# A change to a kernel

A Trainium2 kernel in raw Bass. Each change is traced through the code before it is run; then its result is given, and at the end why.

## The inputs

From the reference program:

~~~python
D_MODEL = 1024
BATCH = 1
SEQ = 256
DEPTH = 2
HEAD_DIM = 64
MIX_WIDTH = D_MODEL
MOBA_HEADS = 6
MLSTM_HEADS = 4
SWA_Q_HEADS = 6
SWA_KV_HEADS = 2
MOBA_WIDTH = MOBA_HEADS * HEAD_DIM
MLSTM_WIDTH = MLSTM_HEADS * HEAD_DIM
SWA_Q_WIDTH = SWA_Q_HEADS * HEAD_DIM
SWA_KV_WIDTH = SWA_KV_HEADS * HEAD_DIM
MOBA_BLOCK = 256
MOBA_TOPK = 3
MOBA_Q_CHUNK = 64
MLSTM_CHUNK = 64
CONV_WIDTH = 4
SWA_WINDOW = 128
ROPE_THETA = 10000.0
D_FF = 4 * D_MODEL
NORM_EPS = 1e-6
IN_SPLITS = (MOBA_WIDTH, MOBA_WIDTH, MOBA_WIDTH, SWA_Q_WIDTH, SWA_KV_WIDTH, SWA_KV_WIDTH, 2 * MLSTM_WIDTH, MLSTM_WIDTH, MLSTM_WIDTH, MLSTM_HEADS, MLSTM_HEADS)
IN_WIDTH = sum(IN_SPLITS)
GRID_W = 64
CTX_LEN = 256
N_Q_HEADS = 8
N_KV_HEADS = 2
GQA_GROUP = N_Q_HEADS // N_KV_HEADS
ATTN_WIDTH = N_Q_HEADS * HEAD_DIM
KV_WIDTH = N_KV_HEADS * HEAD_DIM
CONV_GROUPS = 4
CONV_WIDTH_2 = CONV_GROUPS * 64
CONV_K = 3
FOURIER_GROUPS = 4
FOURIER_GROUP_DIM = 64
N_BRANCHES = 3
D_FF_2 = 4 * D_MODEL
Q_BLOCK = 128
def setup_inputs(seed=0):
    out = dict(first_inputs(seed))
    for name, value in second_inputs(seed + 1).items():
        if name != "x":
            out[name + "_2"] = value
    return out
def setup_inputs(seed=0):
    import zlib
    import numpy as np
    out = dict(_drawn_inputs(seed))
    spreads = {}
    factors = {'conv_b': 4.109,
     'igate_b': 41.654,
     'mlstm_norm': 4.577,
     'moba_q_norm': 8.0,
     'moba_k_norm': 8.0,
     'swa_q_norm': 8.0,
     'swa_k_norm': 8.0,
     'swa_sinks': 3.645,
     'ctx_2': 8.0,
     'c_ctx_2': 3.045,
     'b_mod_2': 4.688,
     'g_norm1_2': 4.441,
     'g_norm2_2': 3.526,
     'g_q_2': 8.0,
     'g_k_2': 8.0}
    for name, (base, spread) in spreads.items():
        noise = np.random.default_rng([zlib.crc32(name.encode()), seed]).standard_normal(out[name].shape)
        drawn = base * np.exp(spread * noise) if base else spread * noise
        out[name] = __import__('jax').numpy.asarray(drawn.astype(out[name].dtype))
    for name, factor in factors.items():
        out[name] = (out[name] * factor).astype(out[name].dtype)
    return out
~~~

## The kernel

This version passes the check below. Parts that the changes do not touch are left out, as marked.

~~~python
from contextlib import ExitStack
from itertools import islice
import numpy as np
import concourse.bass as bass
from concourse import mybir
F32 = mybir.dt.float32
F32R = mybir.dt.float32r
ALU = mybir.AluOpType
ACT = mybir.ActivationFunctionType
AX_X = mybir.AxisListType.X
P = 128
D = 1024
KT = D // P
S = 256
# ... lines 15 to 35 left out
RAW_N, HL_N = 6, 4
# ... lines 37 to 109 left out
NTH = {c: i for i, c in enumerate(SPLITS)}
# ... lines 111 to 122 left out
K_BD = K_CL + 4 * S
K_W = K_BD + 256
def shape_constants():
# ... lines 126 to 137 left out
    ang = np.arange(S, dtype=np.float32)[:, None] * inv[None, :]
    inv2 = (np.float32(10000.0) ** (-np.arange(16, dtype=np.float32) / np.float32(16))).astype(np.float32)
    rows = np.repeat(np.arange(S // 64, dtype=np.float32)[:, None] * inv2, 64, axis=0)
    cols = np.tile(np.arange(64, dtype=np.float32)[:, None] * inv2, (S // 64, 1))
# ... lines 142 to 147 left out
    k = np.arange(S)
    w = 2 * np.pi * ((k[:, None] * k[None, :]) % S) / S
    for f, fn in enumerate((np.cos, np.sin)):
        v = (fn(w) / 16.0).astype(np.float32).reshape(NT, P, S)
        for n in range(NT):
            t[:, K_CL + f * 2 * S + n * S:K_CL + f * 2 * S + (n + 1) * S] = v[n]
# ... lines 154 to 159 left out
def build(nc, a, out):
    with ExitStack() as ctx:
        at = [16512]
        def sb(name, shape, dt=F32, where=None):
            size = 4 * int(np.prod(shape[1:]))
            offset = at[0] if where is None else where
            if where is None:
                at[0] += (size + 31) // 32 * 32
            return nc.alloc_sbuf_tensor_at(name, shape, dt, offset=offset)
        def sem(name):
            return ctx.enter_context(nc.semaphore(name))
        at_raw = at[0]
        RAW = sb("RAW", [P, RAW_N, CW])
        HI = sb("HI", [P, HL_N, CW], F32R)
# ... lines 174 to 181 stand in the diff
        Z = sb("Z", [P, NT, ZW])
        QKT = sb("QKT", [P, NSL // 2, S])
        GN = sb("GN", [P, DEPTH, 4, DH])
        at[0] = at_z + 32768
        at_pm = at[0]
        PM = sb("PM", [P, 2, 512])
# ... lines 188 to 197 left out
        C32 = sb("C32", [P, KT, 32])
# ... lines 199 to 218 left out
        SCL = sb("SCL", [P, DEPTH, 2, KT, 2])
# ... lines 220 to 225 left out
        XP = sb("XP", [P, 4, S + 3])
        CV = sb("CV", [P, 4, S])
# ... lines 228 to 230 left out
        V65 = sb("V65", [P, NT, ML_H, DH + 1], F32, at_ah)
# ... lines 232 to 236 left out
        U2 = sb("U2", [P, 2, 512], F32, at_pm)
        RL = sb("RL", [P, 2, 512], F32, at_pt)
        DG = sb("DG", [P, NT, ML_H, P], F32, at_ptm)
        SG = sb("SG", [P, 4, S], F32, at_ptm)
        SO = sb("SO", [P, NT, ML_H * DH], F32, at_ptm)
        HIDH = sb("HIDH", [P, 2, 4, S], F32R, at_z)
        HIDL = sb("HIDL", [P, 2, 4, S], F32R, at_z + 8192)
# ... lines 244 to 246 left out
        A12 = sb("A12", [P, 2, 2, S], F32, at_yn)
        YT = sb("YT", [P, QH // 2, S], F32, at_yn + 4096)
        UB = sb("UB", [P, 3, 2, S], F32, at_pm)
# ... lines 250 to 257 left out
        QT2 = sb("QT2", [P, 4, S])
        KTB = sb("KTB", [P, 2, 2 * S])
# ... lines 260 to 262 left out
        CXP = sb("CXP", [P, 2, S + 2])
        YC = sb("YC", [P, 2, S])
        YF = sb("YF", [P, 2, S])
# ... lines 266 to 270 left out
        PS = ctx.enter_context(nc.psum_tensor("PS", [P, 8, 512], F32))
# ... lines 272 to 277 left out
        s_used = sem("chunk_used")
        s_gfree = sem("group_evacuated")
        s_ufree = sem("ubank_evacuated")
# ... lines 281 to 326 left out
        s_ms3 = sem("mlstm_scores")
        s_mp = sem("mlstm_probs")
        s_mt = sem("mlstm_transposed")
        s_mtc = sem("mlstm_transposed_copied")
        s_mo = sem("mlstm_output")
        s_h = sem("mlstm_h")
# ... lines 333 to 338 stand in the diff
        s_hl = sem("hidden_low")
        s_out = sem("result_written")
        s_ctx = sem("ctx_loaded")
        s_scl = sem("norm_scales")
        s_pad = sem("conv_pads")
        s_sq2 = sem("qk2_squares")
# ... lines 345 to 381 left out
        def mlp_chunks(up, down, l):
            for i in range(4):
                for j in (2 * i, 2 * i + 1):
                    for h in range(2):
                        yield tiled(up, l, 0, KT, 512 * j + 256 * h, 256), KT, 256
# ... lines 387 to 396 left out
        def chunks1(l):
            w = a["w_in"]
            yield from mod_chunks(LAYERS[l].m_in)
            yield tiled(w, l, 0, KT, C_GATE, 8), KT, 8
            for c in (C_LQK, C_LQK + 256):
                yield tiled(w, l, 0, KT, c, 256), KT, 256
            yield from halves(w, l, 0)
            for c in (512, C_LV + ML_H * DH):
                yield tiled(w, l, 0, KT, c, 256), KT, 256
            for c in (768, 1280):
                yield from halves(w, l, c)
            yield tiled(w, l, 0, KT, C_LV, 256), KT, 256
# ... lines 409 to 413 left out
        def chunk_words(c):
            return KT * 8 if c in NARROW else CW
        def chunks2(q):
            w, l = a["w_in_2"], q.layer
            if q.mini:
                yield tiled(w, l, 0, KT, B_K, 256), KT, 256
            yield from mod_chunks(q.m_in)
            for c in (0, 256, 512, B_F):
                yield tiled(w, l, 0, KT, c, 256), KT, 256
            yield from halves(w, l, B_Q)
            yield tiled(w, l, 0, KT, B_K, 256), KT, 256
# ... lines 425 to 433 left out
            for j in range(2):
                yield from halves(a["w_o_2"], l, 512 * j)
            chunks = mlp_chunks(a["w_ff1_2"], a["w_ff2_2"], l)
            yield next(chunks)
            yield from mod_chunks(q.m_mlp)
# ... lines 439 to 444 stand in the diff
            return norm_scale(e.q, 0, e.stream)
        def norm_scale(q, n, stream):
            return (lambda k: SCL[:, q.layer, n, k, stream:stream + 1],
                    lambda k: MOD[:, q.layer, M_SH[n] + k, stream:stream + 1])
        def pair_of(k):
# ... lines 450 to 454 left out
        def _(sp):
            sp.dma_start(X[:, :, :], a["x"][0].rearrange("(t p) d -> p t d", p=P)).then_inc(s_xin, 16)
            def load(c, src, kt, n):
                if c >= RAW_N:
                    sp.wait_ge(s_used, c - RAW_N + 1 + HL_N)
# ... lines 460 to 494 left out
        def _(pool):
# ... lines 496 to 507 left out
            nc.gpsimd.memset(CXP[:, :, S + 1:S + 2], 0.0).then_inc(s_pad, 1)
# ... lines 509 to 517 left out
        def _(act):
            def cast(dst, src):
                return nc.scalar.copy(dst, src)
            chain = [0]
            def link(ins):
                chain[0] += 1
                ins.then_inc(s_av, 1)
                act.wait_ge(s_av, chain[0])
# ... lines 526 to 540 left out
            def parameters():
                act.wait_ge(s_par, 1)
                cast(PAR[:, 0:120], PS[:, 6, 0:120])
                cast(PAR[:, 128:236], PS[:, 7, 0:108]).then_inc(s_parc, 1)
# ... lines 545 to 547 left out
            def split(c):
                act.wait_ge(s_raw[c % RAW_N], 16 * (c // RAW_N + 1))
                i = NTH[c]
                if i >= HL_N:
                    act.wait_ge(s_used, SPLITS[i - HL_N] + 1 + HL_N)
                n = chunk_words(c)
                cast(HI[:, i % HL_N, 0:n], RAW[:, c % RAW_N, 0:n]).then_inc(s_hi, 1)
# ... lines 555 to 569 left out
            def high(n, scale=None, shift=None, steps=range(4)):
                for s in steps:
                    act.wait_ge(s_tp, n + s - steps[0] + 1)
                    dst = AH[:, 2 * s:2 * s + 2, :].rearrange("p a n -> p (a n)")
                    if scale is None:
                        cast(dst, PS[:, 6 + s % 2, :]).then_inc(s_thi, 1)
# ... lines 576 to 585 left out
                    else:
                        link(last)
                        cast(dst, TMP[:, s % 2, :]).then_inc(s_thi, 1)
            def copy_group(pair, c, dst, n):
                act.wait_ge(s_used, c + 1 + HL_N)
                for t in range(NT):
                    last = cast(dst[:, t, :], PS[:, 2 * pair + t, 0:n])
# ... lines 593 to 596 left out
            def rows_out(m, banks):
                if m.here:
                    for j in range(m.groups):
                        act.wait_ge(s_used, m.at(2 * j + 1) + 1 + HL_N)
                        cast(ROWS[:, j, :], PS[:, banks[j], :]).then_inc(s_mrow, 1)
                    for j in range(2, m.n):
                        ahead(m.at(j))
            def mlp(q, c, u, late=NO_SLOT):
# ... lines 605 to 610 stand in the diff
                                act.wait_ge(s_ctx, 16)
                            sum_squares(CTX if e.stream else X)
                        if e and i == 3 and j == 5:
                            act.wait_ge(s_hl, 16 * q + 16)
                            act.wait_ge(s_scl, 2 * e.q.layer + 1)
                            high(e.t, *scaled_by(e), steps=(0, 1))
# ... lines 617 to 624 stand in the diff
                        if i == 0 and j == 0:
                            rows_out(late, (0,))
            for l in range(DEPTH):
                L = LAYERS[l]
                c0, g0, u0, t0, h0 = L.c_in, GR1 * l, UC1 * l, 3 * l, 12 * l
                if l == 0:
# ... lines 631 to 644 left out
                for k in range(9):
# ... lines 646 to 648 left out
                    if k in (1, 2):
                        act.wait_ge(s_used, c0 + k + 1 + HL_N)
                        j = k - 1
                        cast(XP[:, 2 * j:2 * j + 2, 3:3 + S],
                             PS[:, 4 + j, :].rearrange("p (a n) -> p a n", a=2)).then_inc(s_ufree, 1)
                    if k == 1:
                        act.wait_ge(s_ga, l + 1)
                        link(nc.scalar.activation(GT1[:, :, :], GT1[:, :, :], ACT.Exp))
# ... lines 657 to 677 left out
                def turned(j):
                    w = 512 if j < 5 else 256
                    act.wait_ge(s_qt, 6 * l + j + 1)
                    cast(QKT[:, 2 * j:2 * j + w // 256, :].rearrange("p a n -> p (a n)"),
                         PS[:, 6 + QT_BANK[j], 0:w]).then_inc(s_qtc, 1)
                def weights_turned(j):
                    act.wait_ge(s_mt, 3 * l + j + 1)
                    cast(PTM[:, j, :, :].rearrange("p a n -> p (a n)"), PS[:, 3, :]).then_inc(s_mtc, 1)
# ... lines 686 to 692 left out
                def heads_out(pair):
                    act.wait_ge(s_o, 6 * l + pair + 1 + 1)
                    col = 2 * DH * pair if pair < MOBA_H // 2 else 2 * DH * pair + DH * ML_H
                    for j in range(2):
                        last = cast(YN[:, :, col + DH * j:col + DH * j + DH],
                                    PS[:, 2, 128 * j:128 * j + 128].rearrange("p (t d) -> p t d", t=2))
                    last.then_inc(s_oe, 1)
                def rows_kept(j):
                    act.wait_ge(s_used, L.m_o.c + 2 * j + 2 + HL_N)
                    cast(ROWS4[:, j, :], PS[:, 3, :]).then_inc(s_mrow, 1)
# ... lines 703 to 719 left out
                cast(V65[:, :, :, DH:DH + 1], ONES[:, 0:NT * ML_H].rearrange("p (t h d) -> p t h d", t=NT, d=1))
                cast(V65[:, :, :, 0:DH],
# ... lines 722 to 725 left out
                cast(QK[:, :, NQK + 1, :], QK[:, :, NQK - 2, :]).then_inc(s_qsw, 1)
# ... lines 727 to 749 left out
                act.wait_ge(s_used, L.c_o + 2 + 1 + HL_N)
                high(4 * t0 + 8, gain, steps=(0, 1))
                ahead(L.c_o + 3)
                act.wait_ge(s_used, L.c_o + 3 + 1 + HL_N)
# ... lines 754 to 795 left out
            for q in PASSES:
# ... lines 797 to 812 left out
                def heads_out2(m):
                    act.wait_ge(s_o2, 8 * q.p + 2 * m + 2 + 1)
                    cast(YT[:, m, :], PS[:, 2, 0:S]).then_inc(s_oe2, 1)
# ... lines 816 to 829 left out
                if q.mini:
                    act.wait_ge(s_qk2, q.qk)
                    cast(QK2[:, :, 10, :], QK2[:, :, 9, :])
                    cast(QK2[:, :, 11, :], QK2[:, :, 8, :]).then_inc(s_qw2, 1)
                rows_out(q.m_in, q.mod_banks)
                qt0 = 3 * q.p + (1 if q.mini else 0)
                for k in range(19):
                    ahead(q.ck(k))
                    if MOD_K < k <= MOD_K + q.m_o.n and k % 2:
                        j = (k - MOD_K) // 2 - 1
                        act.wait_ge(s_used, q.m_o.at(2 * j + 1) + 1 + HL_N)
                        cast(ROWS[:, j % 2, :], PS[:, 3, :]).then_inc(s_mrow, 1)
                    if k == 18:
                        act.wait_ge(s_yc, q.p + 1)
                        act.wait_ge(s_fyc, q.p + 1)
                        act.wait_ge(s_used, q.ck(17) + 1 + HL_N)
                        cast(AH[:, 0:2, :], YC[:, :, :])
                        cast(AH[:, 2:4, :], YF[:, :, :]).then_inc(s_yh, 1)
                    if k == 0 and not q.mini:
                        act.wait_ge(s_gfree, q.g + 2)
                    if k < 3:
                        act.wait_ge(s_used, q.ck(k) + 1 + HL_N)
                        cast(UB[:, k, :, :].rearrange("p a n -> p (a n)"), PS[:, 4 + (q.u + k) % 2, :]).then_inc(s_ufree, 1)
# ... lines 853 to 868 left out
                    if k == 7:
                        act.wait_ge(s_fy, q.p + 1)
                        cast(YF[:, :, :].rearrange("p a n -> p (a n)"), PS[:, 6, :]).then_inc(s_fyc, 1)
                    if k == 10:
                        act.wait_ge(s_qk2, q.qk + 1)
                        cast(QK2[:, :, 10, :], QK2[:, :, 9, :])
                        cast(QK2[:, :, 11, :], QK2[:, :, 8, :]).then_inc(s_qw2, 1)
# ... lines 876 to 880 left out
                    if k >= 8 and k % 2 == 0:
                        j = k // 2 - 4
                        act.wait_ge(s_used, q.ck(k) + 1 + HL_N)
# ... lines 884 to 894 left out
                cast(AH[:, 4:8, :], YT[:, :, :]).then_inc(s_ath, 1)
# ... lines 896 to 920 left out
        def _(dve):
            chain = [0]
            def link(ins):
                chain[0] += 1
                ins.then_inc(s_dv, 1)
                dve.wait_ge(s_dv, chain[0])
            tt, ts, stt = nc.vector.tensor_tensor, nc.vector.tensor_scalar, nc.vector.scalar_tensor_tensor
            for s, n in ((s_used, HL_N), (s_gfree, 2), (s_ufree, 2), (s_tlo, 2), (s_qtc, 2), (s_sm, 2), (s_pt, 2), (s_pe, 2), (s_o, 1), (s_oe, 1),
                         (s_qc2, 2), (s_x2, 2), (s_t2, 2), (s_p2, 2), (s_o2, 1), (s_oe2, 1)):
                dve.sem_inc(s, n)
            def split(c):
                dve.wait_ge(s_hi, NTH[c] + 1)
                n = chunk_words(c)
                tt(LO[:, c % RAW_N, 0:n], RAW[:, c % RAW_N, 0:n], HI[:, NTH[c] % HL_N, 0:n].bitcast(F32),
# ... lines 935 to 938 left out
            def norm(n, m, src):
                dve.wait_ge(s_ss, n + 1)
                stt(MS[:, 0:2], SSQ[:, 0, :], EPS, SSQ[:, 1, :], ALU.add, ALU.add).then_inc(s_ms, 1)
                dve.wait_ge(s_rs, m + 1)
                for t in range(NT):
                    last = ts(YN[:, t, :], src[:, t, :], RS[:, t:t + 1], None, ALU.mult)
                last.then_inc(s_src, 1)
            def low(n, scale=None, shift=None, steps=range(4)):
                for s in steps:
                    d = 2 * s
                    hi = AH[:, d:d + 2, :].rearrange("p a n -> p (a n)").bitcast(F32)
                    lo = AL[:, d:d + 2, :].rearrange("p a n -> p (a n)")
                    dve.wait_ge(s_thi, n + s - steps[0] + 1)
                    full = PS[:, 6 + s % 2, :] if scale is None else TMP[:, s % 2, :]
                    if scale is not None and shift is not None and vector_scales(s, shift):
                        for j in range(2):
                            last = ts(TMP[:, s % 2, 256 * j:256 * j + 256], PS[:, 6 + s % 2, 256 * j:256 * j + 256],
                                      scale(d + j), shift(d + j), ALU.mult, ALU.add)
                        link(last)
                    if scale is not None and shift is None:
                        for j in range(2):
                            last = stt(lo[:, 256 * j:256 * j + 256], PS[:, 6 + s % 2, 256 * j:256 * j + 256],
                                       scale(d + j), hi[:, 256 * j:256 * j + 256], ALU.mult, ALU.subtract)
                        last.then_inc(s_tlo, 1)
                    else:
                        tt(lo, full, hi, ALU.subtract).then_inc(s_tlo, 1)
            def inverse_variance(n, m):
                dve.wait_ge(s_ss, n + 1)
                stt(MS[:, 0:2], SSQ[:, 0, :], EPS, SSQ[:, 1, :], ALU.add, ALU.add).then_inc(s_ms, 1)
                dve.wait_ge(s_rs, m + 1)
                tt(VAR[:, :], RS[:, 0:NT], RS[:, 0:NT], ALU.mult).then_inc(s_src, 1)
            def add_group(c, half, res=X, gate=None, g=None, var=None):
                dve.wait_ge(s_used, c + 1 + HL_N)
                cols = slice(512 * half, 512 * half + 512)
                src = [PS[:, 2 * half + t, :] for t in range(NT)]
                if gate is not None:
# ... lines 975 to 977 left out
                    link(last)
                    src = [TM[:, t, :] for t in range(NT)]
                for t in range(NT):
                    if var is None:
                        last = tt(res[:, t, cols], src[t], res[:, t, cols], ALU.add)
                    else:
                        last = stt(res[:, t, cols], src[t], var[:, t:t + 1], res[:, t, cols], ALU.mult, ALU.add)
# ... lines 985 to 989 left out
            def mod_column(g, bank):
                l, k = g // 12, 4 * (g % 12)
                tt(MOD[:, l, k:k + 4, :], PS[:, bank, 0:8].rearrange("p (c s) -> p c s", s=2),
                   PAR[:, 128 + 48 * l + k:132 + 48 * l + k].unsqueeze(2).to_broadcast((P, 4, 2)),
                   ALU.add).then_inc(s_modc, 1)
# ... lines 995 to 999 left out
            def norm_scales(l, n):
                dve.wait_ge(s_modc, 12 * l + 4 + 6 * n)
                g = PAR[:, 32 + 16 * n + 8 * l:40 + 16 * n + 8 * l].unsqueeze(2).to_broadcast((P, KT, 2))
                last = stt(SCL[:, l, n, :, :], MOD[:, l, M_SC[n]:M_SC[n] + 8, :], 1.0, g, ALU.add, ALU.mult)
                if n == 0:
                    last = ts(GQ2[:, l, 0, :], GQ2[:, l, 0, :], ISC, None, ALU.mult)
                last.then_inc(s_scl, 1)
                dve.wait_ge(s_scl, 2 * l + n + 1)
            def mlp(q, c, u, m, later=None):
# ... lines 1009 to 1014 stand in the diff
                        if e and i == 2 and j == 4:
                            if e.stream:
                                norm_scales(e.q.layer, 0)
                            norm(e.norm, e.pow, CTX if e.stream else X)
                        if e and i == 3 and j == 5:
                            low(e.t, *scaled_by(e), steps=(0, 1))
                        if e and i == 3 and j > 5:
                            low(e.t + j - 4, *scaled_by(e), steps=(j - 4,))
                        if j < 4:
# ... lines 1024 to 1032 stand in the diff
                        if i == 0 and j == 1:
                            mod_out(m, (0,))
            norm(0, 0, X)
            split(0)
            low(0, lambda k: PAR[:, k:k + 1])
            for c in range(1, SPLIT_LEAD):
                split(c)
            dve.wait_ge(s_row, 16 * N_ROWS)
            link(ts(NSK[:, :, :], SK[:, :, :], -1.0, None, ALU.mult))
            dve.wait_ge(s_cs, 1)
            link(nc.vector.memset(C32[:, :, :], 0.0))
            tt(C32[:, :, 0:2].rearrange("p k s -> p s k"), PAR[:, 64:80].rearrange("p (s k) -> p s k", s=2),
               SGC[:, :].rearrange("p (s k) -> p s k", s=2), ALU.mult).then_inc(s_c4, 1)
            for l in range(DEPTH):
                L = LAYERS[l]
# ... lines 1048 to 1059 left out
                def qk_squares(r):
                    q, z, n, _ = parts(r)
                    dve.wait_ge(s_sq, 2 * l + r + 1)
                    link(nc.vector.tensor_reduce(MS[:, 0:2 * n].rearrange("p (t h) -> p t h", t=NT), q, AX_X, ALU.add))
                    ts(MS[:, 0:2 * n], MS[:, 0:2 * n], 1.0 / DH, EPS, ALU.mult, ALU.add).then_inc(s_ms, 1)
                def qk_norm(r):
# ... lines 1066 to 1068 left out
                    link(tt(q, z, rs.to_broadcast((P, NT, n, DH)), ALU.mult))
# ... lines 1070 to 1073 left out
                    link(last)
                def qk_sin(r):
# ... lines 1076 to 1079 left out
                    link(tt(z[:, :, :, 32:64], q[:, :, :, 0:32], b, ALU.mult))
                def qk_cos(r):
# ... lines 1082 to 1084 left out
                    link(tt(q2, q2, cos.to_broadcast((P, NT, 2 * n, 32)), ALU.mult))
                    tt(q[:, :, :, 0:32], q[:, :, :, 0:32], z[:, :, :, 0:32], ALU.subtract)
                    tt(q[:, :, :, 32:64], q[:, :, :, 32:64], z[:, :, :, 32:64], ALU.add).then_inc(s_qk, 1)
                def convolve(*js):
                    wc = lambda j, q: PAR[:, 80 + 16 * l + 4 * j + q:81 + 16 * l + 4 * j + q]
                    for j in js:
                        for q in range(4):
                            if j == 0:
                                last = ts(CV[:, q, :], XP[:, q, 0:S], wc(0, q), PAR[:, 112 + 4 * l + q:113 + 4 * l + q],
                                          ALU.mult, ALU.add)
                            else:
                                last = stt(CV[:, q, :], XP[:, q, j:j + S], wc(j, q), CV[:, q, :], ALU.mult, ALU.add)
                        last.then_inc(s_cv, 1) if j == 3 else link(last)
                zero_m, caus = CT[:, K_M:K_M + 128], CT[:, K_M + 128:K_M + 256]
                f = G8[:, :, 4:8]
                for k in range(9):
                    ahead(c0 + k)
                    if k == 1:
                        dve.wait_ge(s_gfree, g0 + 3)
                        link(tt(G8[:, :, :], Z[:, :, Z_GATE:ZW], IFB[:, l:l + 1, :].to_broadcast((P, NT, 8)), ALU.add))
                        stt(GT1[:, :, :], f, -1.0, f, ALU.mult, ALU.min).then_inc(s_ga, 1)
                        mod_out(L.m_in, (2, 3))
                    if k == 2:
                        dve.wait_ge(s_gl, l + 1)
                        stt(GT2[:, :, :], f, 0.0, GT1[:, :, :], ALU.min, ALU.subtract).then_inc(s_lf, 1)
                    if k == 3:
                        dve.wait_ge(s_b, l + 1)
                        link(nc.vector.tensor_copy(BS[:, :, :], PS[:, 6, 0:8].rearrange("p (t h) -> p t h", t=NT)))
                        link(tt(ES[:, :, :], G8[:, :, 0:4], BS[:, :, :], ALU.subtract))
# ... lines 1114 to 1117 left out
                        dve.wait_ge(s_ufree, u0 + 2 + 2)
# ... lines 1119 to 1121 left out
                    if k == 5:
                        convolve(3)
                        dve.wait_ge(s_eb, l + 1)
                        for j in range(3):
                            m = (zero_m if j == 1 else caus).unsqueeze(1).to_broadcast((P, ML_H, P))
                            last = tt(ME[:, j, :, :], PS[:, 6 + j // 2, :].rearrange("p (h n) -> p h n", h=ML_H), m,
                                      ALU.add)
                        link(last)
                        link(nc.vector.tensor_reduce(RMX[:, :, :], ME[:, :, :, :], AX_X, ALU.max))
                    if k == 6:
                        link(tt(RMX[:, 1, :], RMX[:, 1, :], RMX[:, 2, :], ALU.max))
# ... lines 1133 to 1137 left out
                        tt(GT2[:, :, :], BS[:, :, :], RR[:, :, :], ALU.add).then_inc(s_mem, 1)
# ... lines 1139 to 1161 left out
                def maxima(pair):
                    for h in (2 * pair, 2 * pair + 1):
# ... lines 1164 to 1168 left out
                        nc.vector.tensor_tensor_reduce(PM[:, h % 2, 128:384], PS[:, 4 + h % 2, 128:384], old, 1.0, -3e38,
                                                       ALU.add, ALU.max, MX[:, h % 2, 1:2]).then_inc(s_sm, 1)
                        dve.wait_ge(s_sm, h0 + h + 1 + 2)
                        if h < MOBA_H:
                            ts(NB[:, h, :], MX[:, h % 2, :], -ISC, None, ALU.mult).then_inc(s_nb, 1)
# ... lines 1174 to 1214 left out
                ts(MS[:, 0:8], MS[:, 0:8], 1.0 / DH, EPS, ALU.mult, ALU.add).then_inc(s_ms, 1)
# ... lines 1216 to 1222 left out
                tt(SKE[:, :, :], NB[:, 6:12, :], SK[:, l, :].unsqueeze(2).to_broadcast((P, 6, 2)),
                   ALU.add).then_inc(s_ske, 1)
# ... lines 1225 to 1235 left out
                for j in range(4):
                    g = L.m_o.g + j
                    tt(MOD[:, g // 12, 4 * (g % 12):4 * (g % 12) + 4, :],
                       PS[:, 3, 8 * j:8 * j + 8].rearrange("p (c s) -> p c s", s=2),
                       PAR[:, 128 + 48 * (g // 12) + 4 * (g % 12):132 + 48 * (g // 12) + 4 * (g % 12)].unsqueeze(2)
                       .to_broadcast((P, 4, 2)), ALU.add).then_inc(s_modc, 1)
# ... lines 1242 to 1255 left out
            def head_squares(q, n, h1):
# ... lines 1257 to 1260 left out
                ts(MS[:, 0:w], MS[:, 0:w], 1.0 / DH, EPS, ALU.mult, ALU.add).then_inc(s_ms, 1)
            def head_norm(q, m, h1, signal):
# ... lines 1263 to 1272 left out
                last.then_inc(s_qk2, 1) if signal else link(last)
            def merge_step(q, t, n):
# ... lines 1275 to 1277 left out
                else:
                    dve.wait_ge(s_used, q.ck((19, 19, 20, 20, 21, 22)[n]) + 1 + HL_N)
# ... lines 1280 to 1282 left out
                stt(dst, ga, 1.0, PS[:, MERGE_BANK[q.step(t, n) % 4], :], ALU.add, ALU.mult).then_inc(s_mf, 1)
# ... lines 1284 to 1290 left out
            def output_step(q, t, half, R):
                if t == 0:
                    dve.wait_ge(s_bg, 10 * q.p + 8 + half + 1)
                else:
                    dve.wait_ge(s_used, q.c_o + 2 * half + 1 + 1 + HL_N)
# ... lines 1296 to 1299 left out
                tt(R[:, t, cols], TM[:, half, :], R[:, t, cols], ALU.add).then_inc(s_mx, 1)
            def merged_low(q, t):
                for b in range(2):
                    part = slice(4 * b, 4 * b + 4), slice(128 * t, 128 * t + 128)
                    dve.wait_ge(s_th, q.tile(0, t, b) + 1)
                    tt(AL[:, part[0], part[1]], PS[:, 6 + b, :].rearrange("p (a n) -> p a n", a=4),
                       AH[:, part[0], part[1]].bitcast(F32), ALU.subtract).then_inc(s_tl, 1)
            def normed_low(q, t, scale, shift):
# ... lines 1308 to 1312 left out
                for b in range(2):
                    part = slice(4 * b, 4 * b + 4), slice(128 * t, 128 * t + 128)
                    dve.wait_ge(s_th, q.tile(1, t, b) + 1)
                    tt(AL[:, part[0], part[1]], TMP[:, b, :].rearrange("p (a n) -> p a n", a=4),
                       AH[:, part[0], part[1]].bitcast(F32), ALU.subtract).then_inc(s_tl, 1)
            def tile_norm(q, t, R):
                dve.wait_ge(s_ms2, 2 * q.p + t + 1)
                stt(MS[:, t:t + 1], SSQ[:, 0, t:t + 1], EPS, SSQ[:, 1, t:t + 1], ALU.add, ALU.add).then_inc(s_ms, 1)
                dve.wait_ge(s_rs, q.pow + 2 + t + 1)
                ts(YN[:, t, :], R[:, t, :], RS[:, t:t + 1], None, ALU.mult).then_inc(s_nt, 1)
            for q in PASSES:
# ... lines 1324 to 1352 left out
                for k in range(19):
# ... lines 1354 to 1362 left out
                    if k == 18:
                        dve.wait_ge(s_yh, q.p + 1)
                        tt(AL[:, 0:2, :], YC[:, :, :], AH[:, 0:2, :].bitcast(F32), ALU.subtract)
                        tt(AL[:, 2:4, :], YF[:, :, :], AH[:, 2:4, :].bitcast(F32), ALU.subtract).then_inc(s_yl, 1)
                    if k == 3:
                        dve.wait_ge(s_ufree, q.u + 3 + 2)
# ... lines 1369 to 1383 left out
                    if k == 8 and q.stream == 0:
# ... lines 1385 to 1394 left out
                        tt(qk[:, :, :, 32:64], qk[:, :, :, 32:64], z[:, :, :, 32:64], ALU.add).then_inc(s_qk2, 1)
# ... lines 1396 to 1406 left out
                tt(AL[:, 4:8, :], YT[:, :, :], AH[:, 4:8, :].bitcast(F32), ALU.subtract).then_inc(s_atl, 1)
# ... lines 1408 to 1436 left out
        def _(pe):
# ... lines 1438 to 1442 left out
            def transposes(source, n, src, steps=range(4), m=NO_SLOT, banks=(4, 5), first=0, free=0):
# ... lines 1444 to 1449 left out
                for s in range(len(steps)):
# ... lines 1451 to 1453 left out
                    for k in range(2):
                        for t in range(NT):
                            col = 128 * (2 * (s + first) + k)
                            last = nc.tensor.transpose(PS[:, 6 + (s + first) % 2, 256 * k + 128 * t:256 * k + 128 * t + 128],
# ... lines 1458 to 1473 left out
            def arrived(c):
                pe.wait_ge(s_lo, NTH[c] + 1)
            def slot(c, kt, n):
                hi = HI[:, NTH[c] % HL_N, 0:kt * n].rearrange("p (a n) -> p a n", a=kt)
                lo = LO[:, c % RAW_N, 0:kt * n].rearrange("p (a n) -> p a n", a=kt)
                return hi, lo
            def tokens_out(c, bank, kt, n, ah, al, first, last, ts=None, tile=0, tiles=range(NT)):
                arrived(c)
                hi, lo = slot(c, kt, n)
                for t in tiles:
                    o = PS[:, bank + t, 0:n]
                    for j in range(kt):
                        if t == 0:
                            tile_split(ts, tile + j)
                        th, tl = ah[:, j, 128 * t:128 * t + 128], al[:, j, 128 * t:128 * t + 128]
                        mm(o, th, hi[:, j, :], start=first and j == 0, stop=False)
                        mm(o, th, lo[:, j, :], start=False, stop=False)
                        ins = mm(o, tl, hi[:, j, :], start=False, stop=last and j == kt - 1)
                if NT - 1 in tiles:
                    ins.then_inc(s_used, 1)
            def feature_part(c, bank, q, ks, ts=None):
                hi, lo = slot(c, KT, 256)
                o = PS[:, bank, 256 * q:256 * q + 256]
                for j in ks:
                    tile_split(ts, j)
                    wh, wl = hi[:, j, 128 * q:128 * q + 128], lo[:, j, 128 * q:128 * q + 128]
                    mm(o, wh, AH[:, j, :], start=j == 0, stop=False)
                    mm(o, wh, AL[:, j, :], start=False, stop=False)
                    ins = mm(o, wl, AH[:, j, :], start=False, stop=j == KT - 1)
                return ins
            def first_features(c, u, ts, free):
                for j in range(2):
                    pe.wait_ge(s_ufree, u + j + 1)
                    arrived(c + j)
                    feature_part(c + j, 4 + (u + j) % 2, 0, range(0, 4), ts if j == 0 else None)
                residual_turned(free, ts, (2, 3))
                for j in range(2):
                    feature_part(c + j, 4 + (u + j) % 2, 0, range(4, KT), ts if j == 0 else None)
                    feature_part(c + j, 4 + (u + j) % 2, 1, range(KT)).then_inc(s_used, 1)
            def features_out(c, bank, ah, al, ts=None, tiles=None, uses=1):
                arrived(c)
                hi, lo = slot(c, KT, 256)
                for q in range(2):
                    o = PS[:, bank, 256 * q:256 * q + 256]
                    for j in range(KT):
                        if q == 0:
                            tile_split(ts, j)
                        if tiles and q == 0 and j % 4 == 0:
                            pe.wait_ge(s_tl, tiles + j // 4 + 1)
                        wh, wl = hi[:, j, 128 * q:128 * q + 128], lo[:, j, 128 * q:128 * q + 128]
                        mm(o, wh, ah[:, j, :], start=j == 0, stop=False)
# ... lines 1525 to 1530 stand in the diff
                    half_group(c + h, g % 2, h, n)
            def half_tile(c, pair, h, t):
                arrived(c)
                hi, lo = slot(c, 4, 512)
                for j in range(4):
                    th, tl = (w[:, 4 * h + j, 128 * t:128 * t + 128] for w in (AH, AL))
                    o = PS[:, 2 * pair + t, :]
                    mm(o, th, hi[:, j, :], start=h == 0 and j == 0, stop=False)
                    mm(o, th, lo[:, j, :], start=False, stop=False)
                    last = mm(o, tl, hi[:, j, :], start=False, stop=h == 1 and j == 3)
                if t == NT - 1:
                    last.then_inc(s_used, 1)
            def half_group(c, pair, h, n=512, ts=None):
                tokens_out(c, 2 * pair, 4, n, AH[:, 4 * h:4 * h + 4, :], AL[:, 4 * h:4 * h + 4, :], h == 0, h == 1,
                           ts, 4 * h)
            def mod_chunk(m, j, banks, signal=True):
# ... lines 1547 to 1551 left out
                if signal:
                    last.then_inc(s_used, 1)
# ... lines 1554 to 1565 left out
                    pe.wait_ge(s_modc, m.g + m.groups)
            def mlp(q, c, u, m, ts, free=None, tiles=None):
                e = EARLY.get(q)
                if free:
                    first_features(c, u, ts, free)
                for i in range(4):
# ... lines 1572 to 1579 stand in the diff
                            mod_done(m)
                    if i == 0 and q >= DEPTH:
                        pe.wait_ge(s_gtc, 2 * (q - DEPTH) + 2)
                    for j in range(4):
                        b = j // 2
# ... lines 1585 to 1590 stand in the diff
                L = LAYERS[l]
                c0, g0, u0, t0, h0 = L.c_in, GR1 * l, UC1 * l, 3 * l, 12 * l
                pe.wait_ge(s_ufree, u0 + 2)
                pe.wait_ge(s_gfree, g0 + 2)
                ts = transposes(SRC1 * l, 4 * t0, YN, m=L.m_in, banks=(2, 3))
                tokens_out(c0, 0, KT, 8, AH, AL, True, True, ts)
                for j in range(2):
                    pe.wait_ge(s_ufree, u0 + j + 1)
                    features_out(c0 + 1 + j, 4 + j, AH, AL)
# ... lines 1600 to 1651 left out
                def modulation(j):
# ... lines 1653 to 1659 left out
                    last.then_inc(s_used, 1)
# ... lines 1661 to 1672 left out
                tokens_out(c0 + 5, 0, KT, 256, AH, AL, True, True)
                pe.wait_ge(s_gfree, g0 + 4)
                tokens_out(c0 + 6, 2, KT, 256, AH, AL, True, True)
# ... lines 1676 to 1679 left out
                pe.wait_ge(s_ufree, u0 + 2 + 2)
# ... lines 1681 to 1753 left out
                ts = 4 * t0 + 4
# ... lines 1755 to 1785 left out
            def merge_tile(q, t, n):
# ... lines 1787 to 1789 left out
                hi, lo = slot(c, kt, D if b < 2 else 512)
# ... lines 1791 to 1804 left out
                last.then_inc(s_used if t and n in (1, 3, 4, 5) else s_bg, 1)
            def output_tile(q, t, half, h):
                c = q.c_o + 2 * half + h
                arrived(c)
                hi, lo = slot(c, 4, 512)
# ... lines 1810 to 1820 left out
                if t:
                    last.then_inc(s_used, 1)
# ... lines 1823 to 1832 left out
            for q in PASSES:
# ... lines 1834 to 1866 left out
                ts = q.t
# ... lines 1868 to 1873 left out
                for k in range(3):
                    pe.wait_ge(s_ufree, q.u + k + 1)
# ... lines 1876 to 1897 left out
                for k in range(7, 19):
# ... lines 1899 to 1912 left out
                    if k == 10:
                        pe.wait_ge(s_qw2, q.qk + 1)
                        pe.wait_ge(s_fyc, q.p + 1)
                        pe.wait_ge(s_ufree, q.u + 3 + 2)
# ... lines 1917 to 1996 left out
~~~

## The check

Each version is built for the chip and then run in the instruction-level simulator with its race detector on. The run must end, and the outputs must be finite and agree with the reference within bounds. A version can fail by a data race, a semaphore race, a deadlock, NaN or inf, wrong values, a read of memory that it has not written, or a refusal by the build. The simulator fills memory that was never written with NaN and refuses most reads of bytes that still belong to an earlier tile.

## Change 1, to the kernel above

~~~diff
--- before.py
+++ after.py
@@ -174,8 +174,8 @@
         LO = sb("LO", [P, RAW_N, CW], F32R, at_raw)
         X = sb("X", [P, NT, D])
         at_ah = at[0]
-        AH = sb("AH", [P, KT, S], F32R)
-        AL = sb("AL", [P, KT, S], F32R)
+        AHL = sb("AHL", [P, 2, KT, S], F32R)
+        AH, AL = AHL[:, 0, :, :], AHL[:, 1, :, :]
         at_yn = at[0]
         YN = sb("YN", [P, NT, D])
         at_z = at[0]
@@ -333,6 +333,7 @@
         s_hsq = sem("mlstm_h_squares")
         s_v65 = sem("mlstm_values")
         s_so = sem("output_gate")
+        s_up = sem("hidden_part_copied")
         s_rl = sem("hidden_relu")
         s_u2 = sem("hidden_square")
         s_hh = sem("hidden_high")
@@ -439,6 +440,12 @@
             yield from chunks
         LP = PASSES[-1]
         NCH = LP.end
+        def wide(i, j):
+            return i > 0 or j > 1
+        def copies(q, i, j):
+            return 14 * q + 4 * i + j - 1
+        def wide_banks(j):
+            return 4 if j % 2 else 6
         def vector_scales(s, shift):
             return shift is None or s % 2 == 1
         def scaled_by(e):
@@ -605,6 +612,12 @@
                 e = EARLY.get(q)
                 for i in range(4):
                     for j in range(8):
+                        if j < 4 and wide(i, j):
+                            b = wide_banks(j)
+                            act.wait_ge(s_used, c + 8 * i + j + late.n + 1 + HL_N)
+                            act.wait_ge(s_hl, 16 * q + 4 * i + j - 1)
+                            cast(U2[:, j % 2, :].rearrange("p (a n) -> p a n", a=2),
+                                 PS[:, b:b + 2, 0:256]).then_inc(s_up, 1)
                         ahead(c + 8 * i + j + late.n)
                         if e and i == 2 and j == 4:
                             if e.q.p == 0:
@@ -617,8 +630,13 @@
                         if e and i == 3 and j > 5:
                             high(e.t + j - 4, *scaled_by(e), steps=(j - 4,))
                         if j < 4:
-                            act.wait_ge(s_used, c + 8 * i + j + late.n + 1 + HL_N)
-                            nc.scalar.activation(RL[:, j % 2, :], PS[:, 4 + (u + j) % 2, :], ACT.Relu).then_inc(s_rl, 1)
+                            if wide(i, j):
+                                act.wait_ge(s_ufree, u + 4 * i + j + 1 + 2)
+                                up = U2[:, j % 2, :]
+                            else:
+                                act.wait_ge(s_used, c + 8 * i + j + late.n + 1 + HL_N)
+                                up = PS[:, 4 + (u + j) % 2, :]
+                            nc.scalar.activation(RL[:, j % 2, :], up, ACT.Relu).then_inc(s_rl, 1)
                             act.wait_ge(s_rl, 16 * q + 4 * i + j + 1)
                             nc.scalar.activation(HIDH[:, j // 2, 2 * (j % 2):2 * (j % 2) + 2, :].rearrange("p a n -> p (a n)"),
                                                  RL[:, j % 2, :], ACT.Square).then_inc(s_hh, 1)
@@ -1009,6 +1027,11 @@
                 e = EARLY.get(q)
                 for i in range(4):
                     for j in range(8):
+                        if j < 4 and wide(i, j):
+                            b = wide_banks(j)
+                            dve.wait_ge(s_up, copies(q, i, j))
+                            up = U2[:, j % 2, :].rearrange("p (a n) -> p a n", a=2)
+                            tt(up, up, PS[:, b:b + 2, 256:512], ALU.add).then_inc(s_ufree, 1)
                         ahead(c + 8 * i + j + m.n)
                         if later and i == 1 and j == 0:
                             inverse_variance(*later)
@@ -1024,9 +1047,12 @@
                             cols = 2 * (j % 2)
                             hid = HIDH[:, j // 2, cols:cols + 2, :].rearrange("p a n -> p (a n)")
                             dve.wait_ge(s_rl, 16 * q + 4 * i + j + 1)
-                            stt(U2[:, j % 2, :], PS[:, 4 + (u + j) % 2, :], 0.0, RL[:, j % 2, :], ALU.max,
-                                ALU.mult).then_inc(s_ufree, 1)
-                            dve.wait_ge(s_ufree, u + 4 * i + j + 1 + 2)
+                            if wide(i, j):
+                                link(stt(U2[:, j % 2, :], U2[:, j % 2, :], 0.0, RL[:, j % 2, :], ALU.max, ALU.mult))
+                            else:
+                                stt(U2[:, j % 2, :], PS[:, 4 + (u + j) % 2, :], 0.0, RL[:, j % 2, :], ALU.max,
+                                    ALU.mult).then_inc(s_ufree, 1)
+                                dve.wait_ge(s_ufree, u + 4 * i + j + 1 + 2)
                             dve.wait_ge(s_hh, 16 * q + 4 * i + j + 1)
                             tt(HIDL[:, j // 2, cols:cols + 2, :].rearrange("p a n -> p (a n)"),
                                U2[:, j % 2, :], hid.bitcast(F32), ALU.subtract).then_inc(s_hl, 1)
@@ -1525,6 +1551,16 @@
                         mm(o, wh, al[:, j, :], start=False, stop=False)
                         ins = mm(o, wl, ah[:, j, :], start=False, stop=j == KT - 1)
                 ins.then_inc(s_used, uses)
+            def features_wide(c, b):
+                arrived(c)
+                hi, lo = slot(c, KT, 256)
+                for q in range(2):
+                    for j in range(KT):
+                        wh, wl = hi[:, j, 128 * q:128 * q + 128], lo[:, j, 128 * q:128 * q + 128]
+                        mm(PS[:, b + q, :].rearrange("p (a n) -> p a n", a=2), wh, AHL[:, :, j, :],
+                           start=j == 0, stop=False)
+                        ins = mm(PS[:, b + q, 0:256], wl, AH[:, j, :], start=False, stop=j == KT - 1)
+                ins.then_inc(s_used, 1)
             def group(g, c, n=512):
                 pe.wait_ge(s_gfree, g + 1)
                 for h in range(2):
@@ -1572,8 +1608,11 @@
                     for j in range(2 if free and i == 0 else 0, 4):
                         pe.wait_ge(s_ufree, u + 4 * i + j + 1)
                         first = i == 0 and j == 0
-                        features_out(c + 8 * i + j + (0 if first else m.n), 4 + (u + j) % 2, AH, AL,
-                                     ts if first else None, tiles if first else None, 1 + m.n if first else 1)
+                        if wide(i, j):
+                            features_wide(c + 8 * i + j + m.n, wide_banks(j))
+                        else:
+                            features_out(c + 8 * i + j + (0 if first else m.n), 4 + (u + j) % 2, AH, AL,
+                                         ts if first else None, tiles if first else None, 1 + m.n if first else 1)
                         if i == 0 and j == 1:
                             mod_columns(m, (0,))
                         if i == 0 and j == 2:
@@ -1585,6 +1624,8 @@
                         pe.wait_ge(s_hl, 16 * q + 4 * i + 2 * b + 2)
                         tokens_out(c + 8 * i + 4 + j + m.n, 2 * (j % 2), 4, 512, HIDH[:, b, :, :],
                                    HIDL[:, b, :, :], i == 0 and b == 0, i == 3 and b == 1)
+                        if e and i == 3 and j == 0:
+                            pe.wait_ge(s_ufree, u + 4 * i + 2 + 1 + 2)
                         if e and i == 3 and j < 3:
                             transposes(e.src, e.t + j + (j > 0), YN, ((0, 1), (2,), (3,))[j], first=j + (j > 0))
             for l in range(DEPTH):
~~~

### Trace

1. Hunks in order.
 - Allocation: `AH` and `AL` become the two halves of one tensor `AHL` [P, 2, KT, S].
 - New semaphore `s_up`. New helpers `wide(i, j)` (i > 0 or j > 1), `copies`, and `wide_banks` (odd j: banks 4,5; even j: banks 6,7).
 - ACT `mlp`: for wide steps, a cast from `PS[:, b:b + 2, 0:256]` into `U2[j%2]`. Relu then reads `U2` after a wait on `s_ufree`.
 - DVE `mlp`: for wide steps, adds `PS[:, b:b + 2, 256:512]` into `U2` and increments `s_ufree`. The later `stt` runs in place on `U2` under `link`.
 - PE: new `features_wide`, its call, and one new wait on `s_ufree` before the early transposes.

2. Allocation. Old `AH` took 4·8·256 = 8192 bytes and `AL` the next 8192. `AHL` is 16384 bytes from the same `at_ah`. Half 0 lies where `AH` was and half 1 where `AL` was, so `V65` at `at_ah` and everything after it keep their addresses. `AH` is now an access pattern with the integer dim dropped. Its uses slice, rearrange and bitcast it. The kernel already slices patterns again: `half_group` passes `AH[:, 4 * h:4 * h + 4, :]` on, and `tokens_out` indexes `ah[:, j, ...]`. No growth, and each half is written under the same names.

3. Arithmetic of `features_wide`. For each q and j, `wh` multiplies `AHL[:, :, j, :]`, which is 2×256 = 512 moving columns, into one whole bank `b + q`. Columns 0:256 receive wh·AH and 256:512 receive wh·AL. Then `wl`·`AH[:, j, :]` is added into 0:256. The copy plus the add gives wh·AH + wl·AH + wh·AL, the three terms of `features_out`. The output order is q-major, matching `rearrange("p (a n) -> p a n", a=2)` on `U2`. The moving size 512 and one bank per matmul fit the Trainium skill's TensorE limits.

4. Accumulation flags. `start=j==0` sits on the 512-wide matmul, so the bits of the bank are cleared and every column is overwritten once. The `wl` matmul at j = 0 has `start=False` and its 256 columns are already set, so it adds. At j = 1..7 both matmuls add. Does 256:512 suffer because its last matmul carries `stop=False`? The Trainium skill's PSUM page says setting `last_mm` has no observable effect and a synchronised read of a partial sum is allowed. The bank's final matmul does carry `stop=True`. Whether the builder tracks `stop` per column is not shown, so a small doubt stays.

5. PE reuse of banks, with n = 4i + j. The PE waits for `s_ufree` >= u + n + 1, and DVE pre-adds 2, so chunks up to n−2 are freed.
 - n = 2 (banks 6,7): the earlier users are the input transposes. Chunk 0 waited through `tile_split` or `s_tl` for `AL`. `low` follows `high`'s signal, so both PSUM readers should have finished. The body of `tile_split` is left out.
 - n = 3 (banks 4,5): threshold u + 4 = 2 + u + 2, so chunks 0 and 1 are both freed. They held one of banks 4 and 5 each.
 - n = 4 (banks 6,7): threshold u + 5, chunk 2 freed.
 - n = 15 (banks 4,5): chunk 13 freed.
 The same pair recurs every two chunks, so the threshold closes all of them.

6. What the release means. In wide steps `s_ufree` comes from the add, which itself follows `dve.wait_ge(s_up, copies(q, i, j))`. Therefore both PSUM reads are over at the release, and ACT and DVE never read the pair together. `copies` yields 14q + 1 at n = 2, 14q + 2 at n = 3 and 14q + 14 at n = 15. There are 14 casts per call, so the next q starts at 14(q+1) + 1. The count is exact.

7. `U2` slot reuse. Who last touched `U2[j%2]` before ACT's cast? It was chunk n−2, whose last reader is DVE's `HIDL` subtraction, which increments `s_hl`. ACT waits for 16q + 4i + j − 1: n = 2 gives 16q + 1 (chunk 0 done), n = 15 gives 16q + 14 (chunk 13 done). Exact. The aliases of `U2` in the `PM` region were already ordered ahead of DVE's writes at n = 0 and 1, which these waits follow.

8. Chain inside one chunk. ACT cast → `s_up` → DVE add → `s_ufree` (u + n + 3 = 2 + u + n + 1) → ACT Relu → `s_rl` → DVE in-place `stt` under `link` → `HIDL` subtraction. DVE's `stt` overwrites `U2` only after Relu has read it, because it waits for `s_rl`. The DVE add-to-`stt` read-after-write is covered through `s_ufree` on ACT and `s_rl` back, and `link` covers the next one, as the Trainium skill's VectorE page requires.

9. `RL` reuse. The release now comes before DVE reads `RL`, so does chunk n+2's Relu overwrite it too soon? ACT's cast of n+2 first waits for `s_hl` of chunk n, which follows both DVE's `stt` and ACT's Square through `s_hh`. Closed. `HIDH` and `HIDL` for i+1: ACT still waits for `s_used` of the up chunk, which PE issues after the down matmuls of i; the skill states that matmuls complete in order. DVE follows by `s_rl`.

10. Deadlock by moving the wait ahead of `ahead(...)`. ACT and DVE now wait for the current chunk before splitting a future one. PE needs only the current chunk's `HI` and `LO`. The start of DVE splits chunk 0 and then `range(1, SPLIT_LEAD)`, so `ahead` works on later chunks; its body and the constant are left out. For i = 1, j = 0, ACT waits for PE to finish the down chunks of i = 0, the last being the chunk just before. That holds for any lead of at least one. `mod_done(m)` after j = 2 needs `mod_out` at DVE's j = 1, which precedes DVE's wide wait at j = 2. No cycle.

11. Early transposes into banks 6,7 at i = 3. The new wait is u + 12 + 5 = u + 17 = 2 + u + 15, so chunks 0..14 are freed, including j = 2, the last user of 6,7. Chunk 14's features are already issued and its add needs only ACT's copy, so the wait is met. Chunk 15 uses banks 4,5; before PE's j = 2 down step it waits for `s_hl` 16q + 16, which follows chunk 15's add. Hence the next layer's or pass's use of banks 4 and 5 is also safe. `mod_columns(m, (0,))` and `rows_out(late, (0,))` name bank 0 and do not meet 4..7.

12. Legality and semaphores. The add has one PSUM input and one SBUF input of shape [P, 2, 256]; the cast spans two banks, which the Trainium skill's errata page allows in one instruction. The copy on ACT and the output in fp32 SBUF are ordinary. `s_ufree` inside `mlp` is incremented only by DVE, in order, and `s_up` only by ACT. `s_used` still rises by one per chunk; the special `1 + m.n` remains on the narrow first chunk.

13. Weighing. No certain fault appears. The riskiest new access is PE's write of both banks 4 and 5 at n = 3, closed by `pe.wait_ge(s_ufree, u + 4 * i + j + 1)`, and that of banks 6,7 by transposes, closed by the added `s_ufree` wait. The remaining doubt is the builder's view of the unstopped half bank and the unseen bodies. The forecast is that the version passes.

Verdict before the run: it passes the check (chance of passing: 80 in 100).

### Result

The version passed the check. It also gave the right result on a Trainium2 chip.

## Why change 1 passed

A near version read memory that it had not written, or went out of bounds:

~~~text
RuntimeError: Attempt to read data for sbuf tensor AHL_55 (id: 12) accessed memory that's potentially conflicting with
  - AH_53 (line 168, 
~~~

From that version to this one:

~~~diff
--- before.py
+++ after.py
@@ -175,7 +175,6 @@
         X = sb("X", [P, NT, D])
         at_ah = at[0]
-        AH = sb("AH", [P, KT, S], F32R)
-        AL = sb("AL", [P, KT, S], F32R)
-        AHL = sb("AHL", [P, 2, KT, S], F32R, at_ah)
+        AHL = sb("AHL", [P, 2, KT, S], F32R)
+        AH, AL = AHL[:, 0, :, :], AHL[:, 1, :, :]
         at_yn = at[0]
         YN = sb("YN", [P, NT, D])
@@ -617,4 +616,5 @@
                             b = wide_banks(j)
                             act.wait_ge(s_used, c + 8 * i + j + late.n + 1 + HL_N)
+                            act.wait_ge(s_hl, 16 * q + 4 * i + j - 1)
                             cast(U2[:, j % 2, :].rearrange("p (a n) -> p a n", a=2),
                                  PS[:, b:b + 2, 0:256]).then_inc(s_up, 1)
~~~

The place most easily broken is the double naming of the `AH`/`AL` bytes. `features_wide` reads both halves in one moving operand, `AHL[:, :, j, :]`, while ACT and DVE write through `AH` and `AL`. In this version those names are views, `AH, AL = AHL[:, 0, :, :], AHL[:, 1, :, :]`, so the bytes are written and read under one allocation.

The near version kept `AH` and `AL` as own tensors and laid `AHL` over them at the address `at_ah`. Its message names a read of sbuf tensor `AHL_55` that conflicts with `AH_53`: the simulator refused bytes that still belonged to the other tensor, although the addresses agree. That rule comes from the message and the stated check; the first hunk removes its cause.

The near version also lacked `act.wait_ge(s_hl, 16 * q + 4 * i + j - 1)`. That line holds ACT's cast into `U2[:, j % 2, :]` until DVE's `HIDL` subtraction two chunks earlier has read the slot: at i = 0, j = 2 it waits for 16q + 1. The near run stopped at the `AHL` read, so what omitting this wait alone does is not run.

PSUM reuse between up chunks is closed by `pe.wait_ge(s_ufree, u + 4 * i + j + 1)`, and for the early transposes into banks 6 and 7 by the added `pe.wait_ge(s_ufree, u + 4 * i + 2 + 1 + 2)`, since the add that increments `s_ufree` follows the cast through `s_up`.

The trace in hindsight. Step 2 decided the naming risk, by noting that `AH` is now an access pattern, a half of the one tensor `AHL`; step 7 closed the `U2` slot. Step 4's doubt, `stop=False` on the last matmul over columns 256:512, is settled for this build, the simulator and the chip by the two passing runs. Step 5 rested on the left-out body of `tile_split`, and step 10 on the left-out `ahead` and `SPLIT_LEAD`; the passes agree with both but do not print them. Step 13 named PSUM reuse as the riskiest access, while the near version failed on the SBUF naming that step 2 had closed.

To carry over. When a change reads two buffers through one wider operand, check that the writes go through views of that same allocation, not through separate tensors at the same address. When a copy is moved ahead into a scratch slot, check the wait on that slot's last reader.
